# A change to a kernel

A Trainium2 kernel in raw Bass. Each change is traced through the code before it is run; then its result is given, and at the end why.

## The inputs

From the reference program:

~~~python
D_MODEL = 1024
BATCH = 1
SEQ = 256
DEPTH = 1
N_MEM = 256
D_MIX = D_MODEL
D_MLSTM = D_MIX // 2
N_MLSTM_HEADS = 4
MLSTM_HEAD_DIM = D_MLSTM // N_MLSTM_HEADS
MLSTM_CHUNK = 128
CONV_WIDTH = 5
D_GMLP = D_MIX - D_MLSTM
N_GMLP_GROUPS = 4
GMLP_GROUP_DIM = D_GMLP // N_GMLP_GROUPS
GMLP_CHUNK = 128
N_GATES = 4 * N_MLSTM_HEADS
PROJ_COLS = 4 * D_MLSTM + N_GATES + 2 * D_GMLP
N_XATTN_HEADS = 4
XATTN_HEAD_DIM = D_MODEL // N_XATTN_HEADS
N_EXPERT_GROUPS = 4
EXPERTS_PER_GROUP = 8
N_EXPERTS = N_EXPERT_GROUPS * EXPERTS_PER_GROUP
TOP_K_IN_GROUP = 2
D_EXPERT = D_MODEL // 2
MOE_BLOCK = 128
RMS_EPS = 1e-6
LN_EPS = 1e-5
NEG_INIT = -1e30
DEPTH_2 = 2
N_BRANCHES = 3
NORM_EPS = 1e-6
D_HYENA = 512
HYENA_EMB_DIM = 33
HYENA_FILTER_ORDER = 64
HYENA_FAST_DECAY_PCT = 0.3
HYENA_SLOW_DECAY_PCT = 1.5
HYENA_DECAY_TARGET = 1e-2
GLA_HEADS = 4
GLA_KEY_DIM = 512
GLA_VALUE_DIM = 512
GLA_HEAD_K = GLA_KEY_DIM // GLA_HEADS
GLA_HEAD_V = GLA_VALUE_DIM // GLA_HEADS
GLA_CHUNK = 64
def setup_inputs(seed=0):
    out = dict(first_inputs(seed))
    for name, value in second_inputs(seed + 1).items():
        if name != "x":
            out[name + "_2"] = value
    return out
def setup_inputs(seed=0):
    import zlib
    import numpy as np
    out = dict(_drawn_inputs(seed))
    spreads = {}
    factors = {'conv_b': 4.993, 'b_rg': 8.0, 'ln_v_b': 5.698}
    for name, (base, spread) in spreads.items():
        noise = np.random.default_rng([zlib.crc32(name.encode()), seed]).standard_normal(out[name].shape)
        drawn = base * np.exp(spread * noise) if base else spread * noise
        out[name] = jnp.asarray(drawn.astype(out[name].dtype))
    for name, factor in factors.items():
        out[name] = (out[name] * factor).astype(out[name].dtype)
    return out
~~~

## The kernel

This version passes the check below. Parts that the changes do not touch are left out, as marked.

~~~python
import concourse.bass as bass
from concourse import mybir
import contextlib
import numpy as np
F32 = mybir.dt.float32
F32R = mybir.dt.float32r
BF16 = mybir.dt.bfloat16
I32 = mybir.dt.int32
ALU = mybir.AluOpType
ACT = mybir.ActivationFunctionType
AX = mybir.AxisListType
T = 256
# ... lines 13 to 39 left out
N_PAR = _n
# ... lines 41 to 107 left out
class Signal:
    def __init__(self, nc, name, step=1):
        self.sem, self.step, self.n, self.at, self.known = nc.alloc_semaphore(name), step, 0, {}, False
    def up(self, *event):
        self.n += self.step
        if event:
            assert self.at.setdefault(event, self.n) == self.n, (self.sem.name, event)
        return self.sem, self.step
    def __getitem__(self, event):
        event = event if isinstance(event, tuple) else (event,)
# ... lines 118 to 124 left out
    def wait_ge(self, sem, value):
        if self.met.get(sem.name, 0) < value:
            self.met[sem.name] = value
            if self.engine:
                self.engine.wait_ge(sem, value)
    def then_inc(self, sem, step):
        return self
    def matmul(self, *a, **k):
        return self.engine.matmul(*a, **k) if self.engine else self
    def transpose(self, *a):
        return self.engine.transpose(*a) if self.engine else self
    def activation(self, *a, **k):
        return self.engine.activation(*a, **k) if self.engine else self
# ... lines 138 to 147 left out
    def tensor_reduce(self, *a):
        return self.engine.tensor_reduce(*a) if self.engine else self
# ... lines 150 to 196 left out
def homes():
# ... lines 198 to 206 left out
    assert u == U_B2 + R
# ... lines 208 to 210 left out
class Region:
    def __init__(self, nc, start, end):
        self.nc, self.o, self.end = nc, start, end
    def __call__(self, name, shape, dt=F32, keep=True):
# ... lines 215 to 218 left out
        if keep:
            self.o += (n + 31) // 32 * 32
        assert self.o <= self.end, (name, self.o, self.end)
        return t
class Memory:
    def __init__(self, nc):
        def at(name, shape, off, dt=F32):
            return nc.alloc_sbuf_tensor_at(name, shape, dt, offset=off)
# ... lines 227 to 235 stand in the diff
        self.LB = fix("LB", [128, 8, 256], F32R)
        WH_AT = fix.o
        self.WH = fix("WH", [128, NH, 1024], F32R)
        self.PARS = fix("PARS", [128, N_PAR])
        self.CONS = fix("CONS", [128, N_CON])
        self.SM = fix("SM", [128, 240])
        self.CNT = fix("CNT", [128, 8], I32)
        self.JNK = fix("JNK", [128, 2, 512], BF16)
        self.DIAG = fix("DIAG", [128, 2, 128])
        self.RING = fix("RING", [128, R, 2048], keep=False)
        self.RINGL = fix("RINGL", [128, R, 2048], F32R)
        Z, ZEND = fix.o, fix.end
        self.P = [nc.alloc_psum_tensor(f"P{i}", [128, 512], F32) for i in range(8)]
# ... lines 249 to 282 left out
        assert WR_AT + 8192 <= K1_AT - 8192
# ... lines 284 to 295 left out
        assert z.o <= WF_AT
# ... lines 297 to 302 left out
        assert z.o == WR_AT
# ... lines 304 to 330 left out
        assert WF_AT + 4096 + 16384 <= K1_AT - 8192
        self.GF = at("GF", [128, 2, 512], GS_AT)
        self.HTF = at("HTF", [128, 4, 256], GS_AT + 4096)
        self.K0W = at("K0W", [128, 2, 2, 512], HA_AT)
        self.K0 = at("K0", [128, 2, 2, 512], HB_AT)
        z = Region(nc, LA_AT, LA_AT + 8192)
# ... lines 337 to 344 left out
        self.QPC = b2("QPC", [128, 2, 260])
        self.CVT = b2("CVT", [128, 2, 256])
        QT_AT = b2.o
# ... lines 348 to 382 left out
        assert SM_AT + 8192 <= K1_AT
        self.HH = at("HH", [128, 4, 256], OO_AT, F32R)
        self.HL = at("HL", [128, 4, 256], QT_AT, F32R)
        self.GB = at("GB", [128, 1024], LAB_AT)
        self.YB = at("YB", [128, 2, 1024], Z)
        self.FH = at("FH", [128, 4, 256], HB_AT, F32R)
        self.FL = at("FL", [128, 4, 256], HB_AT + 4096, F32R)
        self.GEL = at("GEL", [128, 2, 256], QT_AT)
        self.BN = at("BN", [128, 2, 512], SM_AT)
        self.BT = at("BT", [128, 4, 256], SM_AT + 4096)
        self.RAW = {}
# ... lines 394 to 399 stand in the diff
                          ("ez", K1_AT - 8192), ("ext", Z + 8192), ("eha", HA_AT), ("ela", LA_AT), ("ew0", WH_AT),
                          ("ew1", WH_AT + 8192), ("ew2", WH_AT + 16384)):
            self.slot[name] = at(name, [128, 2048], off)[:, :]
        self.free = {b: [] for b in range(8)}
        self.bank = {}
        self.held = set()
        self.turn, self.misc = 0, 0
    def con(self, name, a=0, b=None, p=128):
        c = CON[name]
        return self.CONS[0:p, c + a:c + (CON_WIDTH.get(name, 128) if b is None else b)]
    def par(self, name, i=0, p=128, p0=0):
        return self.PARS[p0:p0 + p, PAR[name] + i:PAR[name] + i + 1]
    def raw(self, c):
        return self.slot[self.home[c // 2]][:, (c % 2) * 1024:(c % 2) * 1024 + 1024]
    def lo(self, c):
        return self.RINGL[:, self.home[c // 2], (c % 2) * 1024:(c % 2) * 1024 + 1024]
    def hi(self, c):
        return self.WH[:, (c + 1) % NH if c < B2 else (c - B2) % NH, :]
    def next_bank(self, event, hold=False):
        while self.turn % 4 in self.held:
            self.turn += 1
        b = self.turn % 4
        self.turn += 1
        if hold:
            self.held.add(b)
        self.bank[event] = b
        return b
# ... lines 427 to 431 left out
        self.free = {b: [] for b in range(8)}
# ... lines 433 to 438 left out
class Operand:
    def __init__(self, hi, lo, hi_mark, lo_mark):
        self.hi, self.lo, self.hi_mark, self.lo_mark = hi, lo, hi_mark, lo_mark
class Signals:
    def __init__(self, nc):
# ... lines 444 to 447 left out
        self.stream = signal("stream")
# ... lines 449 to 455 left out
        self.hi = signal("hi")
# ... lines 457 to 460 left out
        self.evac = signal("evac")
        self.func = signal("func")
        self.gen_a = signal("gen_a")
        self.lo = signal("lo")
# ... lines 465 to 471 left out
        self.drain = signal("drain")
        self.vec = signal("vec")
        self.conv = signal("conv")
# ... lines 475 to 479 left out
        self.cleared_p = signal("cleared_p")
# ... lines 481 to 492 left out
    def lo_of(self, c):
        return self.lo_p if c in LOW_ON_POOL else self.lo
    def counted(self):
        for sig in self.every:
# ... lines 497 to 510 left out
def lo_half(e, m, s, c):
    e.wait_ge(*s.hi[c])
    e.tensor_tensor(m.lo(c), m.raw(c), plain(m.hi(c)), ALU.subtract).then_inc(*s.lo_of(c).up(c))
# ... lines 514 to 517 left out
def square(e, m, s, x, column, scale, *event, width=512):
    n = s.square.n
    e.wait_ge(s.square.sem, n - 1)
    e.activation(m.JNK[:, n % 2 if n > 1 else 0, 0:width], x, ACT.Square, bias=0.0, scale=scale,
                 accum_out=column).then_inc(*s.square.up(*event))
def mean_square(e, m, s, tag, t, n):
    square(e, m, s, m.X[:, t, n * 512:(n + 1) * 512], m.SM[:, 200 + 2 * t + n:201 + 2 * t + n], (1.0 / D) ** 0.5, tag, t, n)
# ... lines 525 to 552 left out
def rstd_diagonal(e, m, s, tag, t, before=None):
# ... lines 554 to 569 left out
        m.free[b] = [(s.norm_lo, (tag, t, 4 * i + 3))]
def norm_hi(e, m, s, tag, hi, gain, t, i):
    e.wait_ge(*s.turned[tag, t, i])
    for q in range(4):
        k = 4 * i + q
        e.activation(hi[:, k, t * 128:(t + 1) * 128], m.P[4 + 2 * t + i][:, q * 128:(q + 1) * 128], ACT.Copy,
                     scale=m.par(gain, k)).then_inc(*s.norm_hi.up(tag, t, k))
def norm_lo(e, m, s, tag, hi, lo, gain, t, i):
    ta = slice(t * 128, (t + 1) * 128)
    e.wait_ge(*s.norm_hi[tag, t, 4 * i + 3])
    for q in range(4):
        k = 4 * i + q
        e.scalar_tensor_tensor(lo[:, k, ta], m.P[4 + 2 * t + i][:, q * 128:(q + 1) * 128], m.par(gain, k),
                               plain(hi[:, k, ta]), ALU.mult, ALU.subtract).then_inc(*s.norm_lo.up(tag, t, k))
def normed(s, tag, hi, lo):
    return Operand(hi, lo, lambda k, t: (s.norm_hi, (tag, t, k)), lambda k, t: (s.norm_lo, (tag, t, k)))
def stream_t(e, m, s, c, a, freed, kt=8, parts=1):
    hi, lo = m.hi(c), m.lo(c)
    b = m.next_bank(c)
    e.wait_ge(*s.hi[c])
    for q in range(parts):
        out = m.P[b][:, q * 256:(q + 1) * 256]
        for k in range(kt):
            w = slice((q * kt + k) * 128, (q * kt + k + 1) * 128)
            for t in range(2):
                sig, event = a.hi_mark(k, t)
                e.wait_ge(*sig[event])
            for sig, event in m.free[b]:
                e.wait_ge(*sig[event])
            e.matmul(out, hi[:, w], a.hi[:, k, :], start=k == 0, stop=False)
            e.wait_ge(*s.lo_of(c)[c])
            e.matmul(out, lo[:, w], a.hi[:, k, :], start=False, stop=False)
            for t in range(2):
                sig, event = a.lo_mark(k, t)
                e.wait_ge(*sig[event])
# ... lines 605 to 610 stand in the diff
    for i in range(2):
        k = 2 * pairs[j] + i
        w = slice(i * 512, (i + 1) * 512)
        first, last = j == 0 and i == 0, j == 3 and i == 1
        e.wait_ge(*s.hi[c])
        sig, event = a.hi_mark(k, t)
        e.wait_ge(*sig[event])
        if first:
# ... lines 619 to 621 left out
        e.wait_ge(*s.lo_of(c)[c])
        e.matmul(m.P[b][:, :], a.hi[:, k, ta], lo[:, w], start=False, stop=False)
        sig, event = a.lo_mark(k, t)
        e.wait_ge(*sig[event])
        p = e.matmul(m.P[b][:, :], a.lo[:, k, ta], hi[:, w], start=False, stop=last)
    return p
def stream_rows(e, m, s, chunks, j, a, freed, pairs=(0, 1, 2, 3)):
    if j == 0:
        for t in range(2):
            m.next_bank((chunks[0], t), True)
    c = chunks[j]
    hi, lo = m.hi(c), m.lo(c)
    e.wait_ge(*s.hi[c])
    for i in range(2):
        k = 2 * pairs[j] + i
        w = slice(i * 512, (i + 1) * 512)
        for t in range(2):
            b = m.bank[chunks[0], t]
            ta = slice(t * 128, (t + 1) * 128)
            first, last = j == 0 and i == 0, j == 3 and i == 1
            sig, event = a.hi_mark(k, t)
# ... lines 643 to 647 left out
            e.wait_ge(*s.lo_of(c)[c])
            e.matmul(m.P[b][:, :], a.hi[:, k, ta], lo[:, w], start=False, stop=False)
            sig, event = a.lo_mark(k, t)
            e.wait_ge(*sig[event])
            p = e.matmul(m.P[b][:, :], a.lo[:, k, ta], hi[:, w], start=False, stop=last)
            if last and t == 0:
                p.then_inc(*s.stream.up("t0", c))
                m.held.discard(b)
                m.free[b] = [freed(0)]
    p.then_inc(*s.stream.up(c))
    if j == 3:
        m.held.discard(b)
        m.free[b] = [freed(1)]
def stream_tile(e, m, s, c0, j, t, a, freed, pairs=(0, 1, 2, 3)):
    if j == 0:
        m.next_bank((c0, t))
# ... lines 664 to 669 left out
    if j == 3:
        m.free[b] = [freed]
# ... lines 672 to 674 left out
def order(d, t):
    return slice(t * 128, t * 128 + 128) if d == 0 else slice(t * 128 + 127, (t * 128 - 1) if t else None, -1)
# ... lines 677 to 679 left out
def sync_start(e, m, s, A):
    e.dma_start(m.X[:, 0, :], A["x"][0]).then_inc(*s.x_in.up(0))
    e.dma_start(m.CONS[:, 0:128], A["con"][:, 0:128]).then_inc(*s.ident_in.up(0))
    e.dma_start(m.PARS[:, :], A["par"]).then_inc(*s.par_in.up(0))
    fetch(e, m, s, A, 0)
    e.dma_start(m.X[:, 1, :], A["x"][1]).then_inc(*s.x1_in.up(0))
# ... lines 686 to 700 left out
def gpsimd_start(e, m, s):
    e.memset(m.QP[:, :, :], 0.0).then_inc(*s.cleared_p.up("QP"))
    e.memset(m.V1[:, :, :, 128:130], 1.0).then_inc(*s.cleared_p.up("V1"))
    e.memset(m.ONEROW[:, :], 1.0).then_inc(*s.cleared_p.up("ONEROW"))
# ... lines 705 to 715 left out
def tensor_mixer(e, m, s):
    a = normed(s, "mix", m.HA, m.LA)
    norm_turn(e, m, s, "mix", m.X, 0)
    for j in range(3):
        stream_tile(e, m, s, 0, j, 0, a, None)
    norm_turn(e, m, s, "mix", m.X, 1)
# ... lines 722 to 724 left out
    stream_t(e, m, s, 4, a, (s.evac, ("gate", 3)))
# ... lines 726 to 728 left out
    stream_t(e, m, s, 5, a, (s.evac, ("qk", 0)))
    stream_rows(e, m, s, o_chunks, 0, a, o_freed)
    stream_t(e, m, s, 7, a, (s.evac, ("qk", 1)))
    stream_rows(e, m, s, o_chunks, 1, a, o_freed)
    norm_turn(e, m, s, "mem", m.MEM, 0)
    stream_t(e, m, s, 9, a, (s.evac, ("qk", 2)))
    norm_turn(e, m, s, "mem", m.MEM, 1)
    stream_rows(e, m, s, o_chunks, 2, a, o_freed)
    stream_t(e, m, s, 11, a, (s.evac, ("qk", 3)))
    stream_rows(e, m, s, o_chunks, 3, a, o_freed)
    mem = normed(s, "mem", m.HB, m.LB)
    for i in range(4):
        stream_t(e, m, s, QK_CHUNK[4 + i], a, (s.evac, ("qk", 4 + i)))
        stream_t(e, m, s, KX_CHUNK[i], mem, (s.evac, ("kx", i)))
# ... lines 743 to 745 left out
    for sig, event in m.free[7]:
# ... lines 747 to 752 left out
    m.free[7] = [(s.drain, ("columns",))]
    for j in range(4):
        stream_rows(e, m, s, (21, 22, 23, 24), j, a, lambda t: (s.evac, ("gv", t)))
    for i in range(4):
        stream_t(e, m, s, 25 + i, a, (s.evac, ("gu", i)))
    tensor_scores(e, m, s, 0)
    stream_t(e, m, s, 29, mem, (s.evac, ("kx", 4)))
    tensor_scores(e, m, s, 1)
    tensor_numerators(e, m, s, 0)
    stream_t(e, m, s, 30, mem, (s.evac, ("kx", 5)))
# ... lines 763 to 783 left out
    y = Operand(m.HA, m.LA, lambda k, t: (s.act_hi, ("y", k)), lambda k, t: (s.act_lo, ("y", k)))
# ... lines 785 to 790 left out
    for t in range(2):
        for j in range(4):
            if (t, j) == (1, 3):
                norm_turn(e, m, s, "xattn", m.X, 0)
            stream_tile(e, m, s, 43, j, t, y, (s.drain, ("mixed", t, 1)), pairs=WO_PAIRS)
def tensor_scores(e, m, s, h):
    e.wait_ge(*s.func["silu", h // 2 * 2])
    e.wait_ge(*s.func["silu", 4 + h // 2 * 2])
    for sig, event in m.free[4]:
        e.wait_ge(*sig[event])
    for t in range(2):
        ta = slice(t * 128, (t + 1) * 128)
# ... lines 803 to 806 left out
    m.free[4] = [(s.drain, ("weights", h))]
    e.wait_ge(*s.vec["nc"])
    for sig, event in m.free[5]:
# ... lines 810 to 813 left out
    p.then_inc(*s.product.up("gate rows", h))
    m.free[5] = [(s.drain, ("exponents", h))]
def tensor_numerators(e, m, s, h):
    r, b = h % 2, m.next_bank(("caug", h))
    e.wait_ge(*s.drain["kw", h])
    e.wait_ge(*s.cleared_p["V1"])
    for sig, event in m.free[b]:
# ... lines 821 to 825 left out
    m.free[b] = [(s.evac, ("caug", h))]
    e.wait_ge(*s.drain["weights", h])
    for sig, event in m.free[6]:
# ... lines 829 to 833 left out
    m.free[6] = [(s.drain, ("outs", h))]
    for sig, event in m.free[7]:
# ... lines 836 to 838 left out
    m.free[7] = [(s.drain, ("inters", h))]
def tensor_inter(e, m, s, h):
    e.wait_ge(*s.evac["caug", h])
    for d in range(2):
        tb = slice((1 - d) * 128, (1 - d) * 128 + 128)
        p = e.matmul(m.P[7][:, 130 + d * 130:259 + d * 130], m.QK[:, h, tb], m.CA[:, h % 2, d, 0:129], start=True, stop=True)
    p.then_inc(*s.product.up("inter", h))
def tensor_heads(e, m, s, p_):
    b = m.next_bank(("heads", p_))
    e.wait_ge(*s.vec["heads", p_])
    for sig, event in m.free[b]:
# ... lines 850 to 855 left out
    m.free[b] = [(s.act_lo, ("y", 2 * p_ + 1))]
def tensor_spatial(e, m, s, half):
    b = m.next_bank(("spatial", half))
    e.wait_ge(*s.w_s_in[0])
    for sig, event in m.free[b]:
# ... lines 861 to 869 left out
    m.free[b] = [(s.drain, ("gmlp", 2 * half + 1))]
def scalar_mixer(e, m, s):
# ... lines 872 to 878 left out
    norm_hi(e, m, s, "mix", m.HA, "g_mix", 0, 0)
# ... lines 880 to 882 left out
    norm_hi(e, m, s, "mix", m.HA, "g_mix", 0, 1)
# ... lines 884 to 886 left out
    norm_hi(e, m, s, "mix", m.HA, "g_mix", 1, 0)
    norm_hi(e, m, s, "mix", m.HA, "g_mix", 1, 1)
# ... lines 889 to 892 left out
    for kind in range(4):
        e.activation((m.IG if kind < 2 else m.FG)[:, kind % 2, :], m.P[m.bank[4]][32 * kind:32 * kind + 4, 0:256],
                     ACT.Identity, bias=m.par("gate_b", p=4, p0=32 * kind), scale=1.0).then_inc(*s.evac.up("gate", kind))
# ... lines 896 to 925 left out
    e.wait_ge(*s.evac["gate", 3])
# ... lines 927 to 930 left out
    e.activation(rt, rt, ACT.Ln, bias=1.0).then_inc(*s.func.up("log f"))
# ... lines 932 to 940 left out
    for d in range(2):
        ta, tb = slice(d * 128, d * 128 + 128), slice((1 - d) * 128, (1 - d) * 128 + 128)
        e.activation(m.KWR[:, d, :], m.IG[:, d, ta], ACT.Exp, bias=at_end(m.NC, d, d)).then_inc(*s.func.up("kwr", d))
        e.activation(m.SI[:, d, :], m.NC[:, d, tb], ACT.Exp, bias=m.SM[0:4, 16 + d:17 + d]).then_inc(*s.func.up("si", d))
# ... lines 945 to 1024 left out
    norm_hi(e, m, s, "xattn", m.HA, "g_xattn", 0, 0)
    norm_hi(e, m, s, "xattn", m.HA, "g_xattn", 0, 1)
# ... lines 1027 to 1030 left out
def scalar_conv_in(e, m, s, i):
    bank = m.P[m.bank[QK_CHUNK[i]]]
    e.wait_ge(*s.stream[QK_CHUNK[i]])
    e.wait_ge(*s.cleared_p["QP"])
    if i > 1:
        e.wait_ge(*s.conv[i - 2])
    e.activation(m.QP[:, i % 2, 2:258], bank[:, 0:256], ACT.Copy).then_inc(*s.evac.up("qp", i))
    e.activation(m.QK[:, i, :], bank[:, 0:256], ACT.Identity, bias=m.par("conv_b", i),
                 scale=m.par("conv_w", 16 + i)).then_inc(*s.evac.up("qk", i))
# ... lines 1040 to 1047 left out
def scalar_silu(e, m, s, i):
    e.wait_ge(*s.conv[i + 1])
# ... lines 1050 to 1079 left out
def scalar_heads(e, m, s, p):
    e.wait_ge(*s.turn["heads", p])
    e.wait_ge(*s.stream[28])
    for q in (2 * p, 2 * p + 1):
        e.activation(m.HA[:, q, :], m.P[m.bank["heads", p]][:, (q % 2) * 256:(q % 2) * 256 + 256], ACT.Copy,
                     scale=m.par("g_head", q)).then_inc(*s.act_hi.up("y", q))
def scalar_gated(e, m, s, half):
    e.wait_ge(*s.stream[28])
    for g in (2 * half, 2 * half + 1):
        e.wait_ge(*s.drain["gmlp", g])
        e.activation(m.HA[:, 4 + g, :], m.GU[:, g, :], ACT.Copy).then_inc(*s.act_hi.up("y", 4 + g))
def vector_mixer(e, m, s):
# ... lines 1092 to 1103 left out
    norm_lo(e, m, s, "mix", m.HA, m.LA, "g_mix", 0, 0)
    e.wait_ge(*s.x1_in[0])
    vector_square(e, m, s, 1)
    norm_lo(e, m, s, "mix", m.HA, m.LA, "g_mix", 0, 1)
# ... lines 1108 to 1114 left out
    norm_lo(e, m, s, "mix", m.HA, m.LA, "g_mix", 1, 0)
    norm_lo(e, m, s, "mix", m.HA, m.LA, "g_mix", 1, 1)
# ... lines 1117 to 1143 left out
    e.wait_ge(*s.cleared_p["ONEROW"])
# ... lines 1145 to 1224 left out
    norm_lo(e, m, s, "xattn", m.HA, m.LA, "g_xattn", 0, 0)
    norm_lo(e, m, s, "xattn", m.HA, m.LA, "g_xattn", 0, 1)
def vector_square(e, m, s, t):
    e.tensor_tensor_reduce(m.JNK[:, 1, :], m.X[:, t, 512:1024], m.X[:, t, 512:1024], 1.0 / D, 0.0, ALU.mult, ALU.add,
# ... lines 1229 to 1234 left out
def vector_conv(e, m, s, i):
    out = m.QK[:, i, :]
    e.wait_ge(*s.evac["qk", i])
    for j in (0, 1, 3, 4):
        if j:
            e.wait_ge(*s.conv.now)
        e.scalar_tensor_tensor(out, m.QP[:, i % 2, j:j + 256], m.par("conv_w", 8 * j + i), out, ALU.mult,
                               ALU.add).then_inc(*(s.conv.up(i) if j == 4 else s.conv.up()))
# ... lines 1243 to 1252 left out
def vector_weights(e, m, s, h):
    r = h % 2
    e.wait_ge(*s.product["gate rows", h])
# ... lines 1256 to 1271 left out
    for d in range(2):
        c = slice(d * 256, d * 256 + 256)
# ... lines 1274 to 1307 left out
def vector_heads(e, m, s, p):
    e.wait_ge(*s.act_hi["y", 2 * p + 1])
    for q in (2 * p, 2 * p + 1):
        e.scalar_tensor_tensor(m.LA[:, q, :], m.P[m.bank["heads", p]][:, (q % 2) * 256:(q % 2) * 256 + 256],
                               m.par("g_head", q), plain(m.HA[:, q, :]), ALU.mult, ALU.subtract).then_inc(*s.act_lo.up("y", q))
def vector_gated(e, m, s, half):
# ... lines 1314 to 1318 left out
    for g in (2 * half, 2 * half + 1):
        e.wait_ge(*s.act_hi["y", 4 + g])
        e.tensor_tensor(m.LA[:, 4 + g, :], m.GU[:, g, :], plain(m.HA[:, 4 + g, :]),
                        ALU.subtract).then_inc(*s.act_lo.up("y", 4 + g))
def vector_residual(e, m, s, tag, t, half, b, c):
    v = m.X[:, t, half * 512:(half + 1) * 512]
# ... lines 1325 to 1360 left out
def tensor_attend(e, m, s):
    mem = normed(s, "mem", m.HB, m.LB)
    a = normed(s, "xattn", m.HA, m.LA)
    stream_t(e, m, s, 47, mem, (s.evac, ("kx", 6)))
    norm_turn(e, m, s, "xattn", m.X, 1)
    stream_t(e, m, s, 48, mem, (s.evac, ("kx", 7)))
    b = m.next_bank("bias")
    e.wait_ge(*s.vec["bias diagonal"])
    for sig, event in m.free[b]:
        e.wait_ge(*sig[event])
    e.matmul(m.P[b][:, 0:36], m.con("ones", p=36), m.BRD[:, :], start=True, stop=True).then_inc(*s.product.up("bias"))
    m.free[b] = [(s.drain, ("bias",))]
    queries = lambda i: stream_t(e, m, s, 49 + i, a, (s.evac, ("qx", i)))
# ... lines 1374 to 1409 left out
    m.free[b] = [(s.evac, ("att exp", h))]
def tensor_att_turn(e, m, s, h):
    e.wait_ge(*s.vec["att", h])
    for sig, event in m.free[6]:
# ... lines 1414 to 1419 left out
    m.free[6] = [(s.drain, ("att turned", h))]
# ... lines 1421 to 1423 left out
    for sig, event in m.free[7]:
# ... lines 1425 to 1430 left out
    m.free[7] = [(s.act_lo, ("att", 2 * h + 1))]
def scalar_attend(e, m, s):
    scalar_keys_x(e, m, s, 6)
    e.wait_ge(*s.stream[46])
    norm_hi(e, m, s, "xattn", m.HA, "g_xattn", 1, 0)
    norm_hi(e, m, s, "xattn", m.HA, "g_xattn", 1, 1)
# ... lines 1437 to 1475 left out
def scalar_att_exp(e, m, s, h):
# ... lines 1477 to 1480 left out
    for t in range(2):
        p = e.activation(m.PX[:, h % 2, t, :], m.P[4 + h % 2][:, t * 256:(t + 1) * 256], ACT.Exp, bias=sm[:, 2 + t:3 + t],
# ... lines 1483 to 1489 left out
def vector_attend(e, m, s):
# ... lines 1491 to 1493 left out
    e.tensor_scalar(m.BRD[:, :], m.con("ident", 0, 36, p=36), m.par("br", p=36), None,
                    ALU.mult).then_inc(*s.vec.up("bias diagonal"))
# ... lines 1496 to 1498 left out
    e.wait_ge(*s.product["bias"])
    e.tensor_copy(m.BRB[:, :], m.P[m.bank["bias"]][:, 0:36]).then_inc(*s.drain.up("bias"))
# ... lines 1501 to 1532 left out
def vector_att_softmax(e, m, s, h):
# ... lines 1534 to 1536 left out
    e.tensor_reduce(sm[:, 0:2], m.P[b][:, :].rearrange("p (t m) -> p t m", t=2), AX.X, ALU.max).then_inc(*s.vec.up("att top", h))
# ... lines 1538 to 1555 left out
def tensor_route_lower(e, m, s):
    for t in range(2):
        e.wait_ge(*s.drain["attended", t, 0])
    for i in range(2):
        b = 4 + i
        for sig, event in m.free[b]:
            e.wait_ge(*sig[event])
        for q in range(2):
            for t in range(2):
                k = 2 * i + q
                p = e.transpose(m.P[b][:, q * 256 + t * 128:q * 256 + t * 128 + 128], m.X[:, t, k * 128:(k + 1) * 128],
                                m.con("ident"))
        p.then_inc(*s.turn.up("route", i))
        m.free[b] = [(s.act_lo, ("route", 2 * i + 1))]
def tensor_route_upper(e, m, s, t):
    e.wait_ge(*s.drain["attended", t, 1])
    for i in range(2):
        b = 6 - 2 * t + i
        for sig, event in m.free[b]:
            e.wait_ge(*sig[event])
        for q in range(2):
            k = 4 + 2 * i + q
            p = e.transpose(m.P[b][:, q * 128:(q + 1) * 128], m.X[:, t, k * 128:(k + 1) * 128], m.con("ident"))
        p.then_inc(*s.turn.up("route", t, i))
        m.free[b] = [(s.act_lo, ("route", 5 + 2 * i, t))]
def tensor_route(e, m, s):
    b = m.next_bank("logits")
    assert b != 1
    out = m.P[b][0:36, 0:256]
    e.wait_ge(*s.vec["wrl"])
    for sig, event in m.free[b]:
        e.wait_ge(*sig[event])
    for k in range(8):
        if k < 4:
            hi, lo = m.RXH[:, k, :], m.RXL[:, k, :]
            e.wait_ge(*s.act_lo["route", k])
        else:
            hi, lo = m.RUH[:, k - 4, :], m.RUL[:, k - 4, :]
# ... lines 1594 to 1599 left out
        p = e.matmul(out, m.WRH[:, k, :], lo, start=False, stop=k == 7)
        if k % 4 == 3:
            p.then_inc(*s.product.up("logits", k))
    m.free[b] = [(s.evac, ("logits",))]
    e.wait_ge(*s.evac["logits"])
    for sig, event in m.free[1]:
# ... lines 1606 to 1617 left out
    m.free[1] = [(s.count, ("ready",))]
def scalar_route_lower(e, m, s):
    for i in range(2):
# ... lines 1621 to 1623 left out
        for q in range(2):
            k = 2 * i + q
            e.activation(m.RXH[:, k, :], m.P[4 + i][:, q * 256:(q + 1) * 256], ACT.Copy,
                         scale=m.par("g_moe", k)).then_inc(*s.act_hi.up("route", k))
def scalar_route_upper(e, m, s, t, q):
    k = 4 + q
    e.wait_ge(*s.turn["route", t, 1])
    e.activation(m.RUH[:, q, t * 128:(t + 1) * 128], m.P[6 - 2 * t + q // 2][:, (q % 2) * 128:(q % 2) * 128 + 128], ACT.Copy,
                 scale=m.par("g_moe", k)).then_inc(*s.act_hi.up("route", k, t))
def scalar_route(e, m, s):
# ... lines 1634 to 1641 left out
    e.activation(m.NHI[:, 0, :], m.X[:, 0, :], ACT.Copy, scale=m.SM[:, 12:13]).then_inc(*s.norm_hi.up("moe", 0))
# ... lines 1643 to 1645 left out
    e.activation(m.NHI[:, 1, :], m.X[:, 1, :], ACT.Copy, scale=m.SM[:, 13:14]).then_inc(*s.norm_hi.up("moe", 1))
# ... lines 1647 to 1652 left out
def gpsimd_route(e, m, s):
    e.wait_ge(*s.scale["moe", 1])
    e.wait_ge(*s.product["logits", 3])
    e.tensor_tensor(m.XN[:, :], m.X[:, 1, :], m.SM[:, 13:14].broadcast_to([128, 1024]), ALU.mult).then_inc(*s.gained.up("xn"))
# ... lines 1657 to 1671 left out
def vector_route_lower(e, m, s):
    for i in range(2):
        for q in range(2):
            k = 2 * i + q
            e.wait_ge(*s.act_hi["route", 2 * i + 1])
            e.scalar_tensor_tensor(m.RXL[:, k, :], m.P[4 + i][:, q * 256:(q + 1) * 256], m.par("g_moe", k),
                                   plain(m.RXH[:, k, :]), ALU.mult, ALU.subtract).then_inc(*s.act_lo.up("route", k))
def vector_route_upper(e, m, s, t, q):
    k, ta = 4 + q, slice(t * 128, (t + 1) * 128)
    e.wait_ge(*s.act_hi["route", 5 + q // 2 * 2, t])
    e.scalar_tensor_tensor(m.RUL[:, q, ta], m.P[6 - 2 * t + q // 2][:, (q % 2) * 128:(q % 2) * 128 + 128],
                           m.par("g_moe", k), plain(m.RUH[:, q, ta]), ALU.mult, ALU.subtract).then_inc(*s.act_lo.up("route", k, t))
def max_of(e, s, a, top, tag):
    e.tensor_reduce(top, a, AX.X, ALU.max).then_inc(*s.vec.up("top", tag))
# ... lines 1686 to 1693 left out
def first_of(e, s, rest, index, tag):
    e.wait_ge(*s.vec["numbered", tag])
    e.tensor_reduce(index, rest, AX.X, ALU.min).then_inc(*s.vec.up("first", tag))
# ... lines 1697 to 1701 left out
def vector_route(e, m, s):
# ... lines 1703 to 1709 left out
    e.scalar_tensor_tensor(m.NLO[:, 0, :], m.X[:, 0, :], m.SM[:, 12:13], plain(m.NHI[:, 0, :]), ALU.mult,
# ... lines 1711 to 1713 left out
    e.wait_ge(*s.drain["bias"])
# ... lines 1715 to 1754 left out
def vector_route_weights(e, m, s):
# ... lines 1756 to 1762 left out
    e.tensor_reduce(qd, tm, AX.X, ALU.add).then_inc(*s.vec.up("expert gap"))
    e.wait_ge(*s.func["group exp"])
    e.tensor_reduce(pt, tmg, AX.X, ALU.add).then_inc(*s.vec.up("group sum"))
# ... lines 1766 to 1844 left out
        for sig, event in m.free[b]:
# ... lines 1846 to 1849 left out
        m.free[b] = [(s.evac, ("hidden", g))]
# ... lines 1851 to 1859 left out
def tensor_prepare(e, m, s, G, step):
    if step in (2, 3, 4, 5):
# ... lines 1862 to 1866 left out
        for sig, event in m.free[b]:
            e.wait_ge(*sig[event])
        for k in (2 * q, 2 * q + 1):
            out, kc = m.P[b][:, (k % 2) * 256:(k % 2) * 256 + 256], slice(k * 128, (k + 1) * 128)
# ... lines 1871 to 1874 left out
        m.free[b] = [(s.drain, ("xt", G, q))]
# ... lines 1876 to 1878 left out
        for sig, event in m.free[b]:
# ... lines 1880 to 1883 left out
        m.free[b] = [(s.evac, ("swt", G, step - 7))]
# ... lines 1885 to 1889 left out
    for sig, event in m.free[which]:
# ... lines 1891 to 1899 left out
        m.free[which] = [(s.drain, ("hidden", g))] if which else [(s.evac, ("silu", g))]
# ... lines 1901 to 1906 left out
        for sig, event in m.free[2 + n]:
# ... lines 1908 to 1913 left out
        m.free[2], m.free[3] = [(s.evac, ("y", g))], [(s.drain, ("y", g))]
# ... lines 1915 to 1925 left out
    for sig, event in m.free[b]:
# ... lines 1927 to 1929 left out
    m.free[b] = [(s.drain, ("moe", g, t, n))]
# ... lines 1931 to 1939 left out
        for sig, event in m.free[b]:
# ... lines 1941 to 1943 left out
        m.free[b] = [(s.drain, ("sine", l, i))]
# ... lines 1945 to 1949 left out
        for sig, event in m.free[b]:
# ... lines 1951 to 1953 left out
        m.free[b] = [(s.drain, ("taps", l, t, n))]
# ... lines 1955 to 1959 left out
        for sig, event in m.free[b]:
# ... lines 1961 to 1968 left out
        m.free[b] = [(s.evac, ("filter", l, kind, h))]
# ... lines 1970 to 1973 left out
        for sig, event in m.free[b]:
# ... lines 1975 to 1977 left out
        m.free[b] = [(s.drain, ("gain", n))]
# ... lines 1979 to 2033 left out
def vector_experts(e, m, s):
    vector_prepare(e, m, s, 0, 1)
    most = route_row(m, 6, 1)
    e.tensor_reduce(most, m.P[1][:, 192:224], AX.X, ALU.max).then_inc(*s.count.up("most"))
# ... lines 2038 to 2072 left out
def vector_prepare(e, m, s, G, step):
    pair = slice(4 * G, 4 * G + 4)
# ... lines 2075 to 2107 left out
def vector_combine_part(e, m, s, g, t, n):
    v = m.X[:, t, n * 512:(n + 1) * 512]
# ... lines 2110 to 2210 left out
def scalar_general(e, m, s):
    e.wait_ge(*s.count["ready"])
    with e.overflow(m.CNT[0:1, 0:1], CAP):
        e.wait_ge(*s.gen_p["rows"])
        for k in range(8):
            p = e.activation(m.H32[:, k, :], m.P[k // 2][:, (k % 2) * 256:(k % 2) * 256 + 256], ACT.Copy, scale=m.par("g_moe", k))
        p.then_inc(*s.gen_a.up("rows"))
        for ex in range(32):
# ... lines 2219 to 2221 left out
            p.then_inc(*s.gen_a.up("gate", ex))
# ... lines 2223 to 2227 left out
def vector_general(e, m, s):
    e.wait_ge(*s.count["ready"])
    with e.overflow(m.CNT[0:1, 0:1], CAP):
# ... lines 2231 to 2236 left out
        for ex in range(32):
            e.wait_ge(*s.gen_a["gate", ex])
# ... lines 2239 to 2248 left out
            for t in range(2):
                for n in range(2):
                    v = m.X[:, t, n * 512:(n + 1) * 512]
# ... lines 2252 to 2258 left out
def up_chunk(l, i):
    c = chunk_of(l, "ffn", 4)
    return c + i + max(0, i - 4) + max(0, min(i, 20) - 2)
def down_chunk(l, i):
    return up_chunk(l, i + 2) + (1 if i + 2 < 4 else 2) if i < 18 else chunk_of(l, "ffn", 62 + i - 18)
# ... lines 2264 to 2290 left out
def sync_end(e, m, s, A):
    for t in range(2):
        for n in range(2):
            w = slice(n * 512, (n + 1) * 512)
            e.wait_ge(*s.resid[1, 1, t, n])
            e.dma_start(A["out"][0, t * 128:(t + 1) * 128, w], m.X[:, t, w]).then_inc(*s.out.up(t, n))
    e.wait_ge(*s.out.now)
def raw_turn(e, m, s, tag, t, marks):
    for i in range(2):
        b = 4 + 2 * t + i
        sig, event = marks[i]
        e.wait_ge(*sig[event])
        for sig, event in m.free[b]:
            e.wait_ge(*sig[event])
        for q in range(4):
            k = 4 * i + q
            p = e.transpose(m.P[b][:, q * 128:(q + 1) * 128], m.X[:, t, k * 128:(k + 1) * 128], m.con("ident"))
        p.then_inc(*s.turned.up("raw " + tag, t, i))
        m.free[b] = [(s.norm_lo, ("raw " + tag, t, 4 * i + 3))]
# ... lines 2310 to 2316 left out
def tensor_layer(e, m, s, l):
    mix, ffn = f"mix{l}", f"ffn{l}"
    chunk = lambda name, i=0: chunk_of(l, name, i)
    raw = normed(s, "raw " + mix, *m.RAW[mix])
    a = normed(s, mix, m.HA, m.LA)
# ... lines 2322 to 2331 left out
    norm_turn(e, m, s, mix, m.X, 0)
    step(1)
    norm_turn(e, m, s, mix, m.X, 1)
    step(2)
    step(3)
    for i in range(4):
        stream_t(e, m, s, chunk("pool", i), a, (s.evac, ("px", l, i)))
    q = lambda h: stream_t(e, m, s, head_chunk(l, 0, h), a, (s.evac, ("q", l, h)))
    k = lambda h: stream_t(e, m, s, head_chunk(l, 1, h), a, (s.evac, ("k", l, h)))
    hyena = lambda i: stream_t(e, m, s, chunk("hy", i), a, (s.evac, ("hy", l, i)))
    q(0)
    k(0)
    stream_t(e, m, s, chunk("lr"), a, (s.evac, ("lr", l)))
# ... lines 2345 to 2361 left out
    gate = lambda which, i: stream_t(e, m, s, chunk(which, 3 * (i // 2) + i % 2), a, (s.evac, ("sigmoid", l, which, i)))
# ... lines 2363 to 2365 left out
    branch = lambda which, x, p: stream_t(e, m, s, chunk(which, 3 * p + 2), x,
                                          (s.merged if which == "pb" else s.drain, (l, which, p)), kt=4, parts=2)
    gate("pb", 0)
    gate("pb", 1)
    tensor_gla_turn(e, m, s, l)
    branch("pb", pool, 0)
    for p in range(1, 4):
        gate("pb", 2 * p)
        gate("pb", 2 * p + 1)
        branch("pb", pool, p)
    tensor_spectrum(e, m, s, l, 0)
    gate("gb", 0)
    gate("gb", 1)
    tensor_spectrum(e, m, s, l, 1)
    branch("gb", gla, 0)
    gate("gb", 2)
    gate("gb", 3)
    branch("gb", gla, 1)
    gate("gb", 4)
    gate("gb", 5)
    tensor_wave(e, m, s, l)
    branch("gb", gla, 2)
    gate("gb", 6)
    gate("gb", 7)
    branch("gb", gla, 3)
    for p in range(4):
        gate("hb", 2 * p)
        gate("hb", 2 * p + 1)
# ... lines 2394 to 2403 left out
    a = normed(s, ffn, m.HA, m.LA)
    for j in range(2):
        m.next_bank(("bt", l, j), True)
    for t in range(2):
        for j in range(4):
            if (t, j) == (0, 3):
                raw_turn(e, m, s, ffn, 1, [(s.resid, (l, 0, 1, n)) for n in range(2)])
            if (t, j) == (1, 1):
                norm_turn(e, m, s, ffn, m.X, 0)
            if (t, j) == (1, 2):
                norm_turn(e, m, s, ffn, m.X, 1)
            if (t, j) == (1, 3):
# ... lines 2416 to 2426 stand in the diff
            p.then_inc(*s.stream.up(down_chunk(l, i - 2)))
    for t, j in ((0, 0), (0, 1), (0, 2), (1, 0), (0, 3), (1, 1), (1, 2), (1, 3)):
        p = tensor_down_tile(e, m, s, l, 18 + j, t)
        if j == 3:
            m.free[4 + 2 * t] = [(s.drain, ("post", l, 1, t, 0))]
            m.free[5 + 2 * t] = [(s.drain, ("post", l, 1, t, 1))]
        if t == 1:
            p.then_inc(*s.stream.up(down_chunk(l, 18 + j)))
# ... lines 2435 to 2440 left out
        for sig, event in m.free[6 + i]:
# ... lines 2442 to 2454 left out
        for sig, event in m.free[b]:
# ... lines 2456 to 2458 left out
        m.free[b] = [(s.drain, ("decay", l, t, d))]
# ... lines 2460 to 2462 left out
        for sig, event in m.free[b]:
# ... lines 2464 to 2469 left out
        m.free[b] = [(s.evac, ("gla k", l, h, d))]
# ... lines 2471 to 2473 left out
    for sig, event in m.free[5]:
# ... lines 2475 to 2479 left out
    for sig, event in m.free[4]:
# ... lines 2481 to 2490 left out
    m.free[4] = [(s.drain, ("gla scores", l, h))]
# ... lines 2492 to 2498 left out
    m.free[5] = [(s.evac, ("gla state", l, h))]
def tensor_gla_out(e, m, s, l, h):
    hc = slice(h * 128, (h + 1) * 128)
# ... lines 2502 to 2514 left out
        for sig, event in m.free[4 + t]:
# ... lines 2516 to 2522 left out
        for sig, event in m.free[6 + i]:
# ... lines 2524 to 2535 left out
        for sig, event in m.free[b]:
# ... lines 2537 to 2540 left out
        m.free[b] = [(s.drain, ("spectrum", l, h, kind))]
# ... lines 2542 to 2544 left out
        for sig, event in m.free[4 + i]:
# ... lines 2546 to 2566 left out
def tensor_down_tile(e, m, s, l, i, t):
    c, ta = down_chunk(l, i), slice(t * 128, (t + 1) * 128)
    for n in range(2):
        b, w = 4 + 2 * t + n, slice(n * 512, (n + 1) * 512)
# ... lines 2571 to 2578 left out
        e.wait_ge(*s.lo_of(c)[c])
        p = e.matmul(m.P[b][:, :], m.FH[:, i % 4, ta], m.lo(c)[:, w], start=False, stop=i == 21)
# ... lines 2581 to 2590 left out
    hi = m.RAW[tag][0]
    norm_hi(e, m, s, "raw " + tag, hi, gain, t, 0)
    norm_hi(e, m, s, "raw " + tag, hi, gain, t, 1)
def scalar_norm(e, m, s, tag, gain, t):
    norm_hi(e, m, s, tag, m.HA, gain, t, 0)
    norm_hi(e, m, s, tag, m.HA, gain, t, 1)
def scalar_layer(e, m, s, l):
    mix, ffn = f"mix{l}", f"ffn{l}"
    chunk = lambda name, i=0: chunk_of(l, name, i)
    before = (l - 1, 1)
# ... lines 2601 to 2645 left out
    for i in range(4):
# ... lines 2647 to 2649 left out
        e.wait_ge(*s.cleared_p["PXP", l])
# ... lines 2651 to 2656 left out
    e.activation(m.LRT[:, :], m.P[m.bank[c]][:, 0:256], ACT.Identity, bias=m.con("lrone"),
                 scale=1.0).then_inc(*s.evac.up("lr", l))
    for i in range(2):
        e.wait_ge(*s.product["pool", l, i])
        for g in (2 * i, 2 * i + 1):
            e.activation(m.PH[:, g, :], m.P[6 + i][:, (g % 2) * 256:(g % 2) * 256 + 256], ACT.Copy,
                         scale=m.par(f"pool_s{l}", g)).then_inc(*s.act_hi.up("pool", l, g))
    e.preload_act_table_set("natural_log_exp_and_others")
    scalar_query(e, m, s, l, 1)
    for t in range(2):
# ... lines 2667 to 2670 left out
        e.activation(v, v, ACT.Ln, bias=1.0).then_inc(*s.func.up("log decay", l, t))
# ... lines 2672 to 2712 left out
    for i in range(2):
        e.wait_ge(*s.turn["gla", l, i])
        for h in (2 * i, 2 * i + 1):
            e.activation(m.GH[:, h, :], m.P[6 + i][:, (h % 2) * 256:(h % 2) * 256 + 256], ACT.Copy,
                         scale=m.par(f"gla_norm{l}")).then_inc(*s.act_hi.up("gla", l, h))
# ... lines 2718 to 2761 left out
            scalar_norm(e, m, s, ffn, f"ffn_pre{l}", 0)
            hi_until(e, m, s, chunk("ffn", 6))
            scalar_norm(e, m, s, ffn, f"ffn_pre{l}", 1)
    for i in range(22):
        c, r = up_chunk(l, i), i % 2
        hi_until(e, m, s, c + 5)
        if i == 0:
            for j in range(2):
# ... lines 2770 to 2783 stand in the diff
        e.wait_ge(*s.conv["ffn", l, i])
        if i > 1:
            e.wait_ge(*s.act_lo["ffn", l, i - 2])
        e.activation(m.GEL[:, r, :], m.CVT[:, r, :], ACT.Gelu).then_inc(*s.func.up("gelu", l, i))
        e.wait_ge(*s.drain["gated", l, i])
        if i > 3:
            e.wait_ge(*s.stream[down_chunk(l, i - 4)])
        e.activation(m.FH[:, i % 4, :], m.GEL[:, r, :], ACT.Copy).then_inc(*s.act_hi.up("ffn", l, i))
# ... lines 2792 to 2828 left out
def hyena_part(m, i):
    return m.X0[:, i, :] if i < 4 else m.ZV[:, i - 4, :] if i < 8 else m.CVT[:, i % 2, :]
def scalar_hyena(e, m, s, l, i):
    c = chunk_of(l, "hy", i)
    bank = m.P[m.bank[c]]
    hi_until(e, m, s, c + 5)
    e.wait_ge(*s.stream[c])
    e.wait_ge(*s.cleared_p["QPC", l, 0])
    if i > 1:
        e.wait_ge(*s.conv["hy", l, i - 2])
    e.activation(m.QPC[:, i % 2, 2:258], bank[:, 0:256], ACT.Copy).then_inc(*s.evac.up("hy in", l, i))
    if i > 9:
        e.wait_ge(*s.vec["zv", l, i - 2])
    e.activation(hyena_part(m, i), bank[:, 0:256], ACT.Identity, bias=m.par(f"hcb{l}", i),
                 scale=m.par(f"hcw{l}", 12 + i)).then_inc(*s.evac.up("hy", l, i))
# ... lines 2844 to 2863 left out
def gpsimd_layer(e, m, s, l):
# ... lines 2865 to 2868 left out
    e.memset(m.ATT[:, :, :], 0.0).then_inc(*s.cleared_p.up("ATT", l))
    e.memset(m.PXP[:, :, 0:8], 0.0)
    e.memset(m.PXP[:, :, 264:272], 0.0).then_inc(*s.cleared_p.up("PXP", l))
# ... lines 2872 to 2875 left out
    e.memset(m.QPC[:, :, :], 0.0).then_inc(*s.cleared_p.up("QPC", l, 0))
    for g in range(4):
        n, step, src = 272, 1, m.PXP[:, g, :]
        e.wait_ge(*s.evac["px", l, g])
        e.wait_ge(*s.cleared_p["PXP", l])
# ... lines 2881 to 2901 left out
    e.memset(m.QPC[:, :, :], 0.0).then_inc(*s.cleared_p.up("QPC", l, 1))
# ... lines 2903 to 2917 left out
def vector_raw(e, m, s, tag, gain, t):
    hi, lo = m.RAW[tag]
    norm_lo(e, m, s, "raw " + tag, hi, lo, gain, t, 0)
    norm_lo(e, m, s, "raw " + tag, hi, lo, gain, t, 1)
def vector_norm(e, m, s, tag, gain, t):
    norm_lo(e, m, s, tag, m.HA, m.LA, gain, t, 0)
    norm_lo(e, m, s, tag, m.HA, m.LA, gain, t, 1)
# ... lines 2925 to 2929 left out
def vector_post_tile(e, m, s, l, w, t, bank):
# ... lines 2931 to 2937 left out
    for n in range(2):
        x = m.X[:, t, n * 512:(n + 1) * 512]
# ... lines 2940 to 2944 left out
def vector_layer(e, m, s, l):
    mix, ffn = f"mix{l}", f"ffn{l}"
# ... lines 2947 to 2982 left out
    for g in range(4):
        e.wait_ge(*s.act_hi["pool", l, g // 2 * 2 + 1])
        e.scalar_tensor_tensor(m.PL[:, g, :], m.P[6 + g // 2][:, (g % 2) * 256:(g % 2) * 256 + 256],
                               m.par(f"pool_s{l}", g), plain(m.PH[:, g, :]), ALU.mult,
# ... lines 2987 to 3014 left out
    for h in range(4):
        e.wait_ge(*s.act_hi["gla", l, h // 2 * 2 + 1])
        e.scalar_tensor_tensor(m.GL[:, h, :], m.P[6 + h // 2][:, (h % 2) * 256:(h % 2) * 256 + 256], m.par(f"gla_norm{l}"),
# ... lines 3018 to 3052 left out
        if t:
            vector_raw(e, m, s, ffn, f"ffn_pre{l}", 1)
        vector_norm_root(e, m, s, ffn, t, mix)
        vector_scale(e, m, s, ffn, t)
    lo_until(e, m, s, chunk("ffn", 5))
    vector_norm(e, m, s, ffn, f"ffn_pre{l}", 0)
    lo_until(e, m, s, chunk("ffn", 6))
    vector_norm(e, m, s, ffn, f"ffn_pre{l}", 1)
# ... lines 3061 to 3077 stand in the diff
        e.wait_ge(*s.act_hi["ffn", l, i])
        e.tensor_tensor(m.FL[:, i % 4, :], m.GEL[:, r, :], plain(m.FH[:, i % 4, :]),
                        ALU.subtract).then_inc(*s.act_lo.up("ffn", l, i))
        if i == 3:
            vector_halve_gain(e, m, s, l, 1)
        if 1 < i < 20:
            lo_until(e, m, s, down_chunk(l, i - 2) + 5)
    lo_until(e, m, s, chunk("ffn", 66))
    vector_post(e, m, s, l, 1, 0, 0, m.P[4])
# ... lines 3087 to 3094 left out
def vector_final_norm(e, m, s):
# ... lines 3096 to 3106 left out
    for n in range(2):
        for t in range(2):
            mean, y, a, r = rstd_columns(m, t, 200)
            x = m.X[:, t, n * 512:(n + 1) * 512]
# ... lines 3111 to 3122 left out
def vector_hyena(e, m, s, l, i):
# ... lines 3124 to 3126 left out
    for j in (0, 2):
        if j:
            e.wait_ge(*s.conv.now)
        e.scalar_tensor_tensor(out, m.QPC[:, i % 2, j + 1:j + 257], m.par(f"hcw{l}", 12 * j + i), out, ALU.mult,
                               ALU.add).then_inc(*(s.conv.up("hy", l, i) if j else s.conv.up()))
    if i > 7:
        e.wait_ge(*s.conv["hy", l, i])
# ... lines 3134 to 3157 left out
def vector_gla_weights(e, m, s, l, h):
    sv = m.P[4][:, 0:384].rearrange("p (t c) -> p t c", t=2)
    e.wait_ge(*s.product["gla scores", l, h])
    e.wait_ge(*s.cleared_p["ATT", l])
# ... lines 3162 to 3165 left out
    for lo in (0, 64):
        p = e.tensor_tensor(m.ATT[lo:lo + 64, :, lo:lo + 64], m.ATT[lo:lo + 64, :, lo:lo + 64], m.AT2[lo:lo + 64, :, :], ALU.add)
# ... lines 3168 to 3233 left out
def program(nc, A):
# ... lines 3235 to 3257 left out
    assert all(sig.n == sig.total for sig in s.every)
def host_arrays(I):
# ... lines 3260 to 3301 left out
        at = lambda n: c0 + L_AT[n]
# ... lines 3303 to 3322 left out
        up, dn = I["ffn_w_up_2"][l], kt(I["ffn_w_down_2"][l])
# ... lines 3324 to 3342 left out
    par = np.zeros((128, N_PAR), np.float32)
    def vec(name, v):
        v = v.reshape(-1, 128).T if v.size >= 128 else v.reshape(-1, 1)
        par[:v.shape[0], PAR[name]:PAR[name] + v.shape[1]] = v
    for n in ("g_mix", "g_mem", "g_xattn", "g_moe", "g_head", "conv_w", "conv_b"):
        vec(n, I[n][0])
    for i, kind in enumerate((0, 2, 1, 3)):
        par[32 * i:32 * i + 4, PAR["gate_b"]] = I["gate_b"][0][4 * kind:4 * kind + 4]
    par[0:36, PAR["br"]] = np.concatenate([I["b_rg"][0], I["b_re"][0]])
    vec("gfin", I["g_final"])
    for l in range(2):
# ... lines 3354 to 3357 left out
        for i, n in enumerate(("b1", "freq1", "b2", "freq2")):
            par[0:64, PAR[f"hf{l}"] + i] = I[f"hy_filt_{n}_2"][l]
# ... lines 3360 to 3362 left out
        vec(f"fcb{l}", I["ffn_conv_b_2"][l])
    out = {
        "x": I["x"][0].reshape(2, 128, 1024), "mem": I["mem"][0].reshape(2, 128, 1024), "ws": ws, "par": par,
# ... lines 3366 to 3388 left out
~~~

## The check

Each version is built for the chip and then run in the instruction-level simulator with its race detector on. The run must end, and the outputs must be finite and agree with the reference within bounds. A version can fail by a data race, a semaphore race, a deadlock, NaN or inf, wrong values, a read of memory that it has not written, or a refusal by the build. The simulator fills memory that was never written with NaN and refuses most reads of bytes that still belong to an earlier tile. The race detector takes semaphore waits and drains, with what follows from them, as order. Queue order serves between TensorE's matmuls and transposes, except in the row-tile case below; on another engine it does not order a compute instruction's write after an earlier compute instruction's read, whatever the distance. It also counts as data races, when nothing orders them, two engines on one PSUM bank and 32-partition quadrant, reads included; two matmuls from different row tiles of one tiling mode into one bank and quadrant; and two Pool instructions in which different Q7 cores both read or both write the same 16 partitions, the cores being counted from each operand's start partition. A wait on an engine's compute instruction covers its earlier compute instructions. Most reads of SBUF or PSUM bytes last written under another tensor's name are refused, padding included.

## Change 1, to the kernel above

~~~diff
--- before.py
+++ after.py
@@ -227,9 +227,8 @@
         fix = Region(nc, BASE, 229344)
         self.X = fix("X", [128, 2, 1024])
         HA_AT = fix.o
-        self.HA = fix("HA", [128, 8, 256], F32R)
-        LA_AT = fix.o
-        self.LA = fix("LA", [128, 8, 256], F32R)
+        self.A2 = fix("A2", [128, 2, 8, 256], F32R)
+        self.HA, self.LA, LA_AT = self.A2[:, 0, :, :], self.A2[:, 1, :, :], HA_AT + 8192
         HB_AT = fix.o
         self.HB = fix("HB", [128, 8, 256], F32R)
         LB_AT = fix.o
@@ -394,6 +393,7 @@
         for tag, hi_at, lo_at in (("mix0", Z, Z + 8192), ("ffn0", QE_AT, Z + 8192), ("mix1", Z + 8192, Z + 16384),
                                   ("ffn1", QE_AT, Z + 8192)):
             self.RAW[tag] = (at("rh_" + tag, [128, 8, 256], hi_at, F32R), at("rl_" + tag, [128, 8, 256], lo_at, F32R))
+        self.BG = at("BG", [128, 256], QT_AT + 2048)
         self.home, self.follow = homes()
         self.slot = {i: self.RING[:, i, :] for i in range(R)}
         for name, off in (("ek1", K1_AT), ("ef2", WF_AT + 8192), ("ef1", WF_AT), ("ewr", WR_AT), ("egs", Z + 20480),
@@ -605,6 +605,24 @@
             p = e.matmul(out, hi[:, w], a.lo[:, k, :], start=False, stop=k == kt - 1)
     p.then_inc(*s.stream.up(c))
     m.free[b] = [freed]
+def stream_wide(e, m, s, c, a, both, freed):
+    hi, lo = m.hi(c), m.lo(c)
+    b = m.next_bank(c)
+    e.wait_ge(*s.hi[c])
+    for k in range(8):
+        w = slice(k * 128, (k + 1) * 128)
+        for t in range(2):
+            for sig, event in (a.hi_mark(k, t), a.lo_mark(k, t)):
+                e.wait_ge(*sig[event])
+        for sig, event in m.free[b]:
+            e.wait_ge(*sig[event])
+        e.matmul(m.P[b][:, :].rearrange("p (h t) -> p h t", h=2), hi[:, w], both[:, :, k, :], start=k == 0, stop=False)
+        e.wait_ge(*s.lo_of(c)[c])
+        p = e.matmul(m.P[b][:, 0:256], lo[:, w], a.hi[:, k, :], start=False, stop=k == 7)
+    p.then_inc(*s.stream.up(c))
+    m.free[b] = [freed]
+def two_sums(bank):
+    return bank[:, :].rearrange("p (h t) -> p t h", h=2)
 def rows_part(e, m, s, c, j, t, b, a, pairs):
     hi, lo = m.hi(c), m.lo(c)
     ta = slice(t * 128, (t + 1) * 128)
@@ -2416,11 +2434,11 @@
                 tensor_ffn_turn(e, m, s, l, 0)
             stream_tile(e, m, s, chunk("ffn"), j, t, raw, (s.evac, ("bn", l, t)))
     for i in range(22):
-        stream_t(e, m, s, up_chunk(l, i), a, (s.evac, ("up", l, i)))
+        stream_wide(e, m, s, up_chunk(l, i), a, m.A2, (s.drain, ("up", l, i)))
         if i == 0:
             tensor_ffn_turn(e, m, s, l, 1)
         if i > 3:
-            stream_t(e, m, s, up_chunk(l, i) + 1, a, (s.drain, ("gated", l, i)))
+            stream_wide(e, m, s, up_chunk(l, i) + 1, a, m.A2, (s.drain, ("up gate", l, i)))
         if 1 < i < 20:
             for t in range(2):
                 p = tensor_down_tile(e, m, s, l, i - 2, t)
@@ -2770,14 +2788,10 @@
                 e.wait_ge(*s.turn["bt", l, j])
                 e.activation(m.BT[:, 2 * j:2 * j + 2, :], m.P[m.bank["bt", l, j]][:, :].rearrange("p (k t) -> p k t", k=2),
                              ACT.Copy).then_inc(*s.evac.up("bt", l, j))
-        e.wait_ge(*s.stream[c])
-        e.wait_ge(*s.cleared_p["QPC", l, 1])
-        if i > 1:
-            e.wait_ge(*s.conv["ffn", l, i - 2])
-        e.activation(m.QPC[:, r, 2:258], m.P[m.bank[c]][:, 0:256], ACT.Copy).then_inc(*s.evac.up("up in", l, i))
+        e.wait_ge(*s.drain["up", l, i])
         if i > 1:
             e.wait_ge(*s.func["gelu", l, i - 2])
-        e.activation(m.CVT[:, r, :], m.P[m.bank[c]][:, 0:256], ACT.Identity, bias=m.par(f"fcb{l}", i),
+        e.activation(m.CVT[:, r, :], m.QPC[:, r, 2:258], ACT.Identity, bias=m.par(f"fcb{l}", i),
                      scale=m.par(f"fcw{l}", 22 + i)).then_inc(*s.evac.up("up", l, i))
         if i == 0:
             e.preload_act_table_set("gelu_and_others")
@@ -3061,17 +3075,26 @@
     for i in range(22):
         c, r = up_chunk(l, i), i % 2
         lo_until(e, m, s, c + 5)
+        e.wait_ge(*s.stream[c])
+        e.wait_ge(*s.cleared_p["QPC", l, 1])
+        if i > 1:
+            e.wait_ge(*s.conv["ffn", l, i - 2])
+        e.tensor_reduce(m.QPC[:, r, 2:258], two_sums(m.P[m.bank[c]]), AX.X, ALU.add).then_inc(*s.drain.up("up", l, i))
         for j in (0, 2):
             e.wait_ge(*(s.conv.now if j else s.evac["up", l, i]))
             e.scalar_tensor_tensor(m.CVT[:, r, :], m.QPC[:, r, j + 1:j + 257], m.par(f"fcw{l}", 22 * j + i), m.CVT[:, r, :],
                                    ALU.mult, ALU.add).then_inc(*(s.conv.up("ffn", l, i) if j else s.conv.up()))
-        e.wait_ge(*s.func["gelu", l, i])
         if i < 4:
             e.wait_ge(*s.evac["bt", l, i // 2])
             b = m.BT[:, i, :]
         else:
+            b = m.BG[:, :]
             e.wait_ge(*s.stream[c + 1])
-            b = m.P[m.bank[c + 1]][:, 0:256]
+            if i > 4:
+                e.wait_ge(*s.drain["gated", l, i - 1])
+            e.tensor_reduce(b, two_sums(m.P[m.bank[c + 1]]), AX.X, ALU.add).then_inc(*s.drain.up("up gate", l, i))
+            e.wait_ge(*s.drain["up gate", l, i])
+        e.wait_ge(*s.func["gelu", l, i])
         e.tensor_tensor(m.GEL[:, r, :], b, m.GEL[:, r, :], ALU.mult).then_inc(*s.drain.up("gated", l, i))
         if i > 3:
             e.wait_ge(*s.stream[down_chunk(l, i - 4)])
~~~

### Trace

1. The hunks, in order.
- Memory: `HA` and `LA` become halves of `A2` [128, 2, 8, 256] F32R; `LA_AT = HA_AT + 8192`.
- New `BG` [128, 256] fp32 at `QT_AT + 2048`.
- New `stream_wide`: per k, one 512-column matmul over `both[:, :, k, :]` and one 256-column matmul. New view `two_sums`.
- `tensor_layer`: up and gate chunks use `stream_wide`; banks are freed on `drain["up"]` and `drain["up gate"]`.
- `scalar_layer`: the copy into `QPC` goes, with three waits; the `CVT` activation reads `QPC` after `drain["up", l, i]`.
- `vector_layer`: `tensor_reduce` into `QPC[:, r, 2:258]` and into `BG`; the gelu wait moves down.

2. Layout. Each half is 8 × 256 × 4 = 8192 bytes, so `A2` covers the old 16384 bytes and `HB_AT` does not move. The views are indexed again, as in `hi[:, k, t * 128:(t + 1) * 128]` and `m.HA[:, q, :]`; views made by `[:, :]` are sliced the same way in `raw` (`self.slot[...][:, ...]`). Writers and readers of both halves now use the one name `A2`. Aliases at `HA_AT` and `LA_AT` (`K0W`, `eha`, `ela`) keep their offsets. `plain` is left out.

3. The wide matmul. The moving operand `both[:, :, k, :]` is [128, 2, 256] with steps 2048 and 1. The tensor's row is 4096 elements; for k = 7 the last element is 2048 + 7·256 + 255 = 4095, inside the row. The Trainium skill, "SBUF — State Buffer", warns that later dims stay in the same partition, which is what is wanted here. The output is 512 fp32, one bank. At k = 0, `start=True` clears the bank's bits and writes columns 0:512, so every later matmul accumulates. Columns 0:256 collect hi·a.hi plus lo·a.hi, columns 256:512 collect hi·a.lo: the three terms of `stream_t`. `two_sums` puts h innermost, so the `AX.X` add gives [128, 256] of their total. One PSUM input and an SBUF output on VectorE is legal; a rearranged PSUM input to `tensor_reduce` already stands in `vector_att_softmax`. Is `stop` on the 256-wide matmul only a fault? The Trainium skill, "PSUM — Partial Sum Buffer", states that the last flag changes nothing on trn2. Both marks of `a`, for both t, are awaited before the wide matmul reads them.

4. `BG` bytes. `GEL` is [128, 2, 256] fp32, 2048 bytes at `QT_AT`, so `BG` starts right after it and ends at `QT_AT + 3072`. `HL` at `QT_AT` spans 4096 bytes and contains it. Does `rh_ffn` at `QE_AT` overlap? `QE_AT` is left out. The first `BG` write is at i = 4, after `stream[c + 1]`, a TensorE mark later in queue order than every matmul that read `HL` or the raw operands, and a wait covers earlier instructions. `BG` is written whole before its first read. For l = 1, later writes of those bytes under other names follow `resid` of layer 0, downstream of `drain["gated", 0, 21]` through `act_hi` and the down matmuls.

5. `BG` order. The write at i waits `drain["gated", l, i - 1]` for i > 4, the previous reader. The read waits `drain["up gate", l, i]`. At i = 4 no earlier `BG` reader exists in the same layer; at i = 21 the pattern holds. `drain` is raised by VectorE in order up, up gate, gated, and the counts come from `Signal.up`.

6. `QPC[:, r, 2:258]`, write at i. Earlier readers at i − 2 are the two VectorE taps and now the ScalarE activation. `conv["ffn", l, i - 2]` marks the j = 2 tap, which covers the j = 0 tap, which itself waited `evac["up", l, i - 2]`, the activation. The memset is covered by `cleared_p["QPC", l, 1]`. Readers at i: ScalarE waits `drain["up", l, i]`; the taps wait `evac["up", l, i]`, which follows from it. Columns 1 and 258, read by slices 1:257 and 3:259, come from the memset.

7. Removed ScalarE waits: `stream[c]`, `cleared_p`, `conv[i - 2]`. All three now stand before the reduce, and ScalarE inherits them through `drain["up"]`. The `CVT[:, r]` write keeps `func["gelu", l, i - 2]`, which waited `conv["ffn", l, i - 2]`. The `evac` event "up in" is dropped; no printed line waits on it.

8. Bank rotation over 0 to 3. The two "bt" banks are taken with hold; where they are released is left out. `tensor_ffn_turn(l, 1)` follows up(0) on TensorE. ScalarE at i = 0 waits `turn["bt", l, j]`, then `drain["up", l, 0]`; VectorE's up(0) reduce needs only `stream[c]`, issued before the turn. With only two banks, up(2) would wait `drain["up", 0]`, which needs nothing later. From i = 4 with four banks, up(i) reuses the bank of up(i − 2) and gate(i) that of gate(i − 2), each freed by its reduce, the only reader. ScalarE no longer touches those banks, so no conflict with ScalarE arises there; TensorE and VectorE are ordered by `stream` and the free marks. The bt banks are read by ScalarE; their free marks are in the omitted function, unchanged.

9. Is there a cycle? VectorE at i: `lo_until(c + 5)`, then `stream[c]`. `lo_half(c + 4)` needs `hi[c + 4]`, which ScalarE issues at the top of its iteration i, after finishing i − 1, which needs `drain["gated", i - 1]` from VectorE's previous trip. `hi_until` is left out; its waits are unchanged and were met before ScalarE's own `stream[c]` wait in the same position. TensorE up(i) needs `lo[c]`, made on an earlier trip, and a bank freed at trip i − 2 or earlier.

10. The moved wait. `stream[c + 1]` now comes before `func["gelu", l, i]`. Gate(i) follows up(i) on TensorE and needs `hi[c + 1]`, `lo[c + 1]` and a bank freed on an earlier trip; none depends on gelu(i). TensorE's preceding down(i − 3) needs `act_hi` and `act_lo` of i − 3, long done. With i = 4: `up_chunk` = c0 + 4 + 0 + 2, gate c0 + 7, `down_chunk(2)` = c0 + 8; VectorE has run `lo_until` with end c0 + 11. With i = 21: up at c0 + 56, gate c0 + 57, then the tail at 62 onward uses `lo_until(chunk("ffn", 66))`. Each gate bank is freed earlier in VectorE's trip than before, and the waits traced here show no loop.

11. Values. The sum is the same three products, with one fp32 add moved from PSUM to VectorE; the centre tap reads the same totals from `QPC`.

12. Weighing. No printed line shows a race, a cycle or an unwritten read. The remaining risks lie in unseen lines: the build's handling of the 3-D float32r matmul operands and the layout near `QT_AT + 2048`. The riskiest new access is the rewrite of `QPC[:, r, 2:258]` after ScalarE's read, closed by `e.wait_ge(*s.conv["ffn", l, i - 2])`. The version is expected to pass.

Verdict before the run: it passes the check (chance of passing: 77 in 100).

### Result

The version passed the check.

## Why change 1 passed

A near version read memory that it had not written, or went out of bounds:

~~~text
RuntimeError: Attempt to read data for sbuf tensor A2_193 (id: 150) accessed memory that's potentially conflicting with
  - HA_50 (line 218, 
~~~

From that version to this one (the hunks that bear on the fault; one other is left out):

~~~diff
--- before.py
+++ after.py
@@ -228,7 +228,6 @@
         self.X = fix("X", [128, 2, 1024])
         HA_AT = fix.o
-        self.HA = fix("HA", [128, 8, 256], F32R)
-        LA_AT = fix.o
-        self.LA = fix("LA", [128, 8, 256], F32R)
+        self.A2 = fix("A2", [128, 2, 8, 256], F32R)
+        self.HA, self.LA, LA_AT = self.A2[:, 0, :, :], self.A2[:, 1, :, :], HA_AT + 8192
         HB_AT = fix.o
         self.HB = fix("HB", [128, 8, 256], F32R)
@@ -396,6 +395,4 @@
             self.RAW[tag] = (at("rh_" + tag, [128, 8, 256], hi_at, F32R), at("rl_" + tag, [128, 8, 256], lo_at, F32R))
         self.BG = at("BG", [128, 256], QT_AT + 2048)
-        self.A2 = at("A2", [128, 2, 8, 256], HA_AT, F32R)
-        assert LA_AT == HA_AT + 8192
         self.home, self.follow = homes()
         self.slot = {i: self.RING[:, i, :] for i in range(R)}
~~~

The change holds because the two operand halves that `stream_wide` reads in one matmul are written and read under one tensor name. `self.HA, self.LA, LA_AT = self.A2[:, 0, :, :], self.A2[:, 1, :, :], HA_AT + 8192` makes both halves views of `A2`. What `norm_hi` writes through `m.HA` and `norm_lo` through `m.LA` therefore belongs to `A2` when `both[:, :, k, :]` reads it. Each half is 8 × 256 × 4 = 8192 bytes, so later offsets stay put.

The near version kept `fix("HA", ...)` and `fix("LA", ...)` and laid `at("A2", [128, 2, 8, 256], HA_AT, F32R)` over them. The halves were written as `HA` and `LA` and read as `A2`. The message names that pair: a read of `A2_193` conflicting with `HA_50`. The reading instruction is not named; it is likely the wide matmul, the only printed user of `m.A2` there.

The rule comes from the check's statement and the message: most reads of bytes last written under another tensor's name are refused. It is not a skill-page rule. The near version addressed the same bytes behind the same `hi_mark` and `lo_mark` waits, so the message shows a naming refusal; chip behaviour is not run. Other aliases over these bytes, such as `K0W` and `eha`, stand unchanged, and their writers are left out.

The trace in hindsight. Step 2 decided it: "Writers and readers of both halves now use the one name `A2`." Steps 5 and 6 closed the new `BG` and `QPC` orderings.

Step 8 is false in "From i = 4 ... up(i) reuses the bank of up(i − 2) and gate(i) that of gate(i − 2)". Gates start at i = 4, so, if all four banks rotate from up(0) on (the release of the held banks is left out), up(4), gate(4), up(5) and gate(5) reuse the banks of up(0) to up(3); the pattern holds from i = 6. Step 8 is also false in "VectorE's up(0) reduce needs only `stream[c]`": the reduce stands behind `lo_until(e, m, s, c + 5)` and `e.wait_ge(*s.cleared_p["QPC", l, 1])` as well.

Step 2 (`plain`), step 4 (`QE_AT`), step 8 (release of the held banks) and step 9 (`hi_until`) rested on left-out lines. The pass settles, for build and simulator, the 3-D float32r operands and the placement of `BG`.

To carry over. When a change reads two adjacent buffers as one wider operand, check that the writers reach those bytes through views of the tensor being read. The simulator refuses most reads through a second allocation at the same offset when the bytes were last written under the first tensor's name.
